# A change to a kernel

A Trainium2 kernel in Tile. Each change is traced through the code before it is run; then its result is given, and at the end why.

## The inputs

From the reference program:

~~~python
D_MODEL = 2048
BATCH = 1
SEQ = 256
DEPTH = 1
D_MIX = D_MODEL
ATTN_WIDTH = D_MIX // 2
HGRN_WIDTH = D_MIX - ATTN_WIDTH
ATTN_HEAD_DIM = 128
N_ATTN_HEADS = ATTN_WIDTH // ATTN_HEAD_DIM
HGRN_HEAD_DIM = 128
N_HGRN_HEADS = HGRN_WIDTH // HGRN_HEAD_DIM
IN_COLS = 3 * ATTN_WIDTH + 4 * HGRN_WIDTH
MOBA_BLOCK = 256
MOBA_TOPK = 3
MOBA_Q_BLOCK = 64
HGRN_CHUNK = 64
N_GROUPS = 4
EXPERTS_PER_GROUP = 4
N_EXPERTS = N_GROUPS * EXPERTS_PER_GROUP
TOPK_IN_GROUP = 2
D_EXPERT = D_MODEL // 2
RMS_EPS = 1e-6
kernel_name = "hymba_moba_hgrn2_hmoe_block"
_drawn_inputs = setup_inputs
def setup_inputs(seed: int = 0) -> dict:
    key = jax.random.key(seed)
    ks = jax.random.split(key, 16)
    f32 = jnp.float32
    def nrm(k, shape, scale):
        return jax.random.normal(k, shape, f32) * scale
    return {
        "x": nrm(ks[0], (BATCH, SEQ, D_MODEL), 1.0),
        "norm_mix_g": 1.0 + nrm(ks[1], (DEPTH, D_MODEL), 0.02),
        "w_in": nrm(ks[2], (DEPTH, D_MODEL, IN_COLS), D_MODEL ** -0.5),
        "hgrn_lb_logits": nrm(ks[3], (DEPTH + 1, HGRN_WIDTH), 0.5),
        "hgrn_out_norm_g": 1.0 + nrm(ks[4], (DEPTH, HGRN_HEAD_DIM), 0.02),
        "w_out": nrm(ks[5], (DEPTH, D_MIX, D_MODEL), D_MIX ** -0.5),
        "norm_ffn_g": 1.0 + nrm(ks[6], (DEPTH, D_MODEL), 0.02),
        "w_group_router": nrm(ks[7], (DEPTH, D_MODEL, N_GROUPS), D_MODEL ** -0.5),
        "b_group_router": nrm(ks[8], (DEPTH, N_GROUPS), 0.01),
        "w_expert_router": nrm(ks[9], (DEPTH, N_GROUPS, D_MODEL, EXPERTS_PER_GROUP), D_MODEL ** -0.5),
        "b_expert_router": nrm(ks[10], (DEPTH, N_GROUPS, EXPERTS_PER_GROUP), 0.01),
        "w_gate": nrm(ks[11], (DEPTH, N_EXPERTS, D_MODEL, D_EXPERT), D_MODEL ** -0.5),
        "w_up": nrm(ks[12], (DEPTH, N_EXPERTS, D_MODEL, D_EXPERT), D_MODEL ** -0.5),
        "w_down": nrm(ks[13], (DEPTH, N_EXPERTS, D_EXPERT, D_MODEL), D_EXPERT ** -0.5),
        "final_norm_g": 1.0 + nrm(ks[14], (D_MODEL,), 0.02),
    }
def setup_inputs(seed=0):
    import zlib
    import numpy as np
    out = dict(_drawn_inputs(seed))
    spreads = {}
    factors = {'hgrn_out_norm_g': 3.393,
     'b_group_router': 6.41,
     'b_expert_router': 21.365,
     'final_norm_g': 7.759,
     'norm_ffn_g': 4.038}
    for name, (base, spread) in spreads.items():
        noise = np.random.default_rng([zlib.crc32(name.encode()), seed]).standard_normal(out[name].shape)
        drawn = base * np.exp(spread * noise) if base else spread * noise
        out[name] = __import__('jax').numpy.asarray(drawn.astype(out[name].dtype))
    for name, factor in factors.items():
        out[name] = (out[name] * factor).astype(out[name].dtype)
    return out
~~~

## The kernel

This version passes the check below.

~~~python
from collections import deque
from contextlib import ExitStack
import concourse.bass as bass
import concourse.tile as tile
from concourse import mybir
from concourse.bass import ds
from concourse._compat import with_exitstack
F32 = mybir.dt.float32
F32R = mybir.dt.float32r
BF16 = mybir.dt.bfloat16
I32 = mybir.dt.int32
U8 = mybir.dt.uint8
AF = mybir.ActivationFunctionType
ALU = mybir.AluOpType
AX = mybir.AxisListType
PSUM = bass.MemoryType.PSUM
P = 128
T = 256
NT = 2
D = 2048
NC = D // P
H = 8
DH = 128
NG = 4
NE = 16
DE = 1024
CAP = 64
EPS = 1e-6
SCALE = DH ** -0.5
FAR = 1000.0
LEVELS = (1, 2, 4, 8, 16, 32, 64)
@with_exitstack
def hybrid_block_kernel(
    ctx: ExitStack,
    tc: tile.TileContext,
    x, norm_mix_g, w_in, hgrn_lb_logits, hgrn_out_norm_g, w_out, norm_ffn_g,
    w_group_router, b_group_router, w_expert_router, b_expert_router,
    w_gate, w_up, w_down, final_norm_g,
    out,
):
    nc = tc.nc
    mm = nc.tensor.matmul
    V = nc.vector
    S = nc.scalar
    cst = ctx.enter_context(tc.tile_pool(name="cst", bufs=1, side="left"))
    xpool = ctx.enter_context(tc.tile_pool(name="xpool", bufs=1, side="left"))
    cm = tc.alloc_tile_pool(name="cm", bufs=1, side="right")
    arena = ctx.enter_context(tc.tile_pool(name="arena", bufs=1, side="left"))
    pm = tc.alloc_tile_pool(name="pm", bufs=1, space=PSUM)
    def area(s, shape, dtype=F32, name="ar"):
        return arena.tile(shape, dtype, name=name, tag=f"a{s}")
    def pair(s, name):
        t = area(s, [P, 2, 1024], name=name)
        return t[:, 0], t[:, 1]
    def pbig():
        return pm.tile([P, 1024], F32, name="pp", tag="pp", bufs=2)
    def psmall():
        return pm.tile([P, 512], F32, name="pw", tag="pw", bufs=3)
    w_in_v = w_in[0].rearrange("(c p) f -> p c f", p=P)
    w_out_v = w_out[0].rearrange("(c p) f -> p c f", p=P)
    in_cols = []
    for g in range(2):
        in_cols += [1024 + 512 * g, 512 * g, 2048 + 512 * g]
    for g in range(2):
        in_cols += [4096 + 512 * g, 3072 + 512 * g, 5120 + 512 * g, 6144 + 512 * g]
    wseq = [(w_in_v, c, 4, col) for col in in_cols for c in range(0, NC, 4)]
    half0 = [(512 * b, 512) for b in range(4)]
    half1 = half0[:3] + [(1536, 256), (1792, 256)]
    for c0, blocks in ((0, half0), (8, half1)):
        wseq += [(w_out_v, c0 + c, 2048 // w, col) for col, w in blocks
                 for c in range(0, 8, 2048 // w)]
    raws = {}
    lastraw = None
    def issue_raw(i):
        nonlocal lastraw
        if i < len(wseq):
            src, c, k, col = wseq[i]
            w = 2048 // k
            raw = area(17 + i % 2, [P, k, w], name="raw")
            for h in ((0, k // 2), (k // 2, k)) if i == 0 else ((0, k),):
                lastraw = nc.sync.dma_start(
                    out=raw[:, h[0]:h[1]], in_=src[:, c + h[0]:c + h[1], col:col + w]).ins
            raws[i] = raw
    X = xpool.tile([P, NT, D], F32, name="X")
    xv = x[0].rearrange("(n p) d -> p n d", p=P)
    grow = cm.tile([16, P], F32, name="grow")
    S.dma_start(out=grow, in_=norm_mix_g.rearrange("o (c p) -> (o c) p", p=P))
    rows = cm.tile([32, P], F32, name="rows")
    frow = cst.tile([16, P], F32, name="frow")
    def load_x(q):
        nc.sync.dma_start(out=X[:, :, q * 512:(q + 1) * 512], in_=xv[:, :, q * 512:(q + 1) * 512])
    load_x(0)
    issue_raw(0)
    load_x(1)
    issue_raw(1)
    load_x(2)
    load_x(3)
    S.dma_start(out=rows[0:16], in_=norm_ffn_g.rearrange("o (c p) -> (o c) p", p=P))
    S.dma_start(out=rows[16:32], in_=hgrn_lb_logits.rearrange("a (h p) -> (a h) p", p=P))
    S.dma_start(out=frow, in_=final_norm_g.rearrange("(c p) -> c p", p=P))
    ident = cst.tile([P, P], F32, name="ident")
    nc.gpsimd.memset(ident, 1.0)
    nc.gpsimd.affine_select(out=ident, in_=ident, compare_op=ALU.is_equal, fill=0.0,
                            base=0, pattern=[[-1, P]], channel_multiplier=1)
    ones_f = cm.tile([P, 1], F32, name="ones_f")
    nc.gpsimd.memset(ones_f, 1.0)
    masks = {}
    for m in LEVELS[:5]:
        nb = 64 // m
        mf = cm.tile([P, nb, m], F32, name="mf", tag="mf", bufs=2)
        nc.gpsimd.memset(mf, 1.0)
        nc.gpsimd.affine_select(out=mf, in_=mf, compare_op=ALU.is_ge, fill=0.0, base=0,
                                pattern=[[-2 * m, nb], [0, m]], channel_multiplier=1)
        nc.gpsimd.affine_select(out=mf, in_=mf, compare_op=ALU.is_ge, fill=0.0, base=m - 1,
                                pattern=[[2 * m, nb], [0, m]], channel_multiplier=-1)
        mk = cm.tile([P, nb, m], U8, name=f"mask{m}")
        nc.gpsimd.tensor_copy(mk, mf)
        masks[m] = mk
    dist0 = cm.tile([P, P], F32, name="dist0")
    dist1 = cm.tile([P, T], F32, name="dist1")
    for dt_, n in ((dist0, 0), (dist1, 1)):
        w = P * (n + 1)
        nc.gpsimd.iota(dt_, pattern=[[1, w]], base=-P * n, channel_multiplier=-1,
                       allow_small_or_imprecise_dtypes=True)
        nc.gpsimd.affine_select(out=dt_, in_=dt_, compare_op=ALU.is_ge, fill=-1e37,
                                base=P * n, pattern=[[-1, w]], channel_multiplier=1)
    slot = cst.tile([P, P], F32, name="slot")
    nc.gpsimd.iota(slot.rearrange("p (a s) -> p a s", a=2), pattern=[[0, 2], [1, CAP]],
                   base=-int(FAR), channel_multiplier=0, allow_small_or_imprecise_dtypes=True)
    before = cst.tile([P, P], BF16, name="before")
    nc.gpsimd.memset(before, 1.0)
    nc.gpsimd.affine_select(out=before, in_=before, compare_op=ALU.is_ge, fill=0.0,
                            base=-1, pattern=[[1, P]], channel_multiplier=-1)
    ones = cst.tile([P, P], BF16, name="ones")
    nc.gpsimd.memset(ones, 1.0)
    fold = cst.tile([P, 20], F32, name="fold")
    nc.gpsimd.memset(fold, 0.0)
    for j in range(4):
        nc.gpsimd.affine_select(out=fold, in_=fold, compare_op=ALU.not_equal, fill=1.0,
                                base=-32 * j, pattern=[[-1, 20]], channel_multiplier=1)
    rev = cst.tile([P, 4], F32, name="rev")
    nc.gpsimd.iota(rev, pattern=[[-1, 4]], base=4, channel_multiplier=0,
                   allow_small_or_imprecise_dtypes=True)
    ssq = cst.tile([P, NT, 5], F32, name="ssq")
    rf = cst.tile([P, NT], F32, name="rf")
    nc.gpsimd.memset(rf, 1.0)
    rin = cm.tile([P, NT], F32, name="rin")
    def rstd(dst, src, width):
        V.tensor_scalar(dst, src, 1.0 / width, EPS, ALU.mult, ALU.add)
        V.reciprocal(dst, dst)
        S.activation(dst, dst, AF.Sqrt)
    hTh = [area(0 + i, [P, 8, T], F32R, name="hTh") for i in range(2)]
    hTl = [area(2 + i, [P, 8, T], F32R, name="hTl") for i in range(2)]
    oTh = [area(4 + i, [P, 8, T], F32R, name="oTh") for i in range(2)]
    oTl = [area(6 + i, [P, 8, T], F32R, name="oTl") for i in range(2)]
    cols = cst.tile([P, 48], F32, name="cols")
    gmix = cols[:, 0:16]
    gffn = cols[:, 16:32]
    def columns(dst, src, k):
        pc = psmall()
        nc.tensor.transpose(pc[:, :k], src, ident[:k, :k])
        V.tensor_copy(dst, pc[:, :k])
    columns(gmix, grow, 16)
    bgq = deque()
    def step(k=1):
        while k and bgq:
            try:
                next(bgq[0])
                k -= 1
            except StopIteration:
                bgq.popleft()
    def drain():
        while bgq:
            step()
    pieces = [(e, kind, i) for e in range(NE) for kind in range(3) for i in range(8)]
    first = [15, 16, 10, 11, 0, 1, 2, 3, 12, 13, 9, 14, 8, 4, 6, 17, 18, 5, 7, 19, 20, 21]
    NSLOT = len(first)
    alias = first[13:16]
    cycle = [s for s in first if s not in alias]
    loaded = {}
    nxt = 0
    def slot_of(idx):
        return first[idx] if idx < NSLOT else cycle[(idx - NSLOT) % len(cycle)]
    def load():
        nonlocal nxt
        e, kind, i = pieces[nxt]
        wt = area(slot_of(nxt), [P, 2048], name="wt")
        if kind < 2:
            src = (w_gate, w_up)[kind][0, e].rearrange("(c p) f -> p c f", p=P)
            nc.sync.dma_start(out=wt.rearrange("p (a b) -> p a b", a=2),
                              in_=src[:, 2 * i:2 * i + 2, :])
        elif e < NE - 1:
            nc.sync.dma_start(out=wt, in_=w_down[0, e, i * P:(i + 1) * P, :])
        else:
            b, hf = i // 2, i % 2
            k = 4 if b < 3 else 2
            for a in range(0, 4, k):
                r0 = (hf * 4 + a) * P
                nc.sync.dma_start(
                    out=wt.rearrange("p (a b) -> p a b", a=4)[:, a:a + k],
                    in_=w_down[0, e, r0:r0 + k * P, b * 512:(b + 1) * 512].rearrange(
                        "(c p) f -> p c f", p=P))
        loaded[nxt] = wt
        nxt += 1
    unit = 0
    ahead = {12, 20, 100, 104}
    ahead |= {112 + u for u in (1, 3, 6, 8, 11, 13, 16, 18, 21, 23, 26, 30)}
    def units():
        nonlocal unit
        i = unit // 2
        raw = raws.pop(i)
        k = raw.shape[1] // 2
        for hf in range(2):
            t = area(19 + unit % 3, [P, 2, k, 1024 // k], F32R, name="whl")
            S.activation(t[:, 0], raw[:, k * hf:k * hf + k], AF.Copy)
            V.tensor_tensor(t[:, 1], raw[:, k * hf:k * hf + k], t[:, 0].bitcast(F32),
                            ALU.subtract)
            if hf == 1:
                issue_raw(i + 2)
            if unit in ahead:
                with tc.issue_after(lastraw):
                    load()
            unit += 1
            yield t[:, 0], t[:, 1]
    def proj_t(hook=None):
        pp = pbig()
        for c4 in range(0, NC, 4):
            for c2, (hi, lo) in enumerate(units()):
                c = c4 + 2 * c2
                if hook:
                    hook(c)
                for k in range(2):
                    ah, al = hTh[c // 8][:, c % 8 + k], hTl[c // 8][:, c % 8 + k]
                    for j in range(4):
                        cs = slice(j * P, (j + 1) * P)
                        o = pp[:, j * T:(j + 1) * T]
                        st = c == 0 and k == 0
                        sp = c == NC - 2 and k == 1
                        mm(o, hi[:, k, cs], ah, start=st and j % 2 == 0, stop=False,
                           skip_group_check=True)
                        mm(o, hi[:, k, cs], al, start=False, stop=False, skip_group_check=True)
                        mm(o, lo[:, k, cs], ah, start=False, stop=sp, skip_group_check=True)
                step()
        return pp.rearrange("p (h t) -> p h t", h=4)
    def proj_n(aTh, aTl, c0=0, c1=NC, w=512):
        pp = pbig().rearrange("p (n f) -> p n f", n=2)[:, :, 0:w]
        c = c0
        while c < c1:
            for hi, lo in units():
                for k in range(1024 // w):
                    for n in range(NT):
                        ts = slice(n * P, (n + 1) * P)
                        ah, al = aTh[c // 8][:, c % 8, ts], aTl[c // 8][:, c % 8, ts]
                        mm(pp[:, n], ah, hi[:, k], start=c == c0, stop=False)
                        mm(pp[:, n], ah, lo[:, k], start=False, stop=False)
                        mm(pp[:, n], al, hi[:, k], start=False, stop=c == c1 - 1)
                    c += 1
                step()
        return pp
    h_last = [None]
    def h_chunks(c):
        pt = psmall().rearrange("p (k t) -> p k t", k=2)
        for k in range(2):
            for n in range(NT):
                nc.tensor.transpose(pt[:, k, n * P:(n + 1) * P],
                                    X[:, n, (c + k) * P:(c + k + 1) * P], ident)
        for k in range(2):
            dh, dl = hTh[c // 8][:, c % 8 + k], hTl[c // 8][:, c % 8 + k]
            h_last[0] = S.activation(dh, pt[:, k], AF.Copy, scale=gmix[:, c + k:c + k + 1]).ins
            V.scalar_tensor_tensor(dl, pt[:, k], gmix[:, c + k:c + k + 1], dh.bitcast(F32),
                                   ALU.mult, ALU.subtract)
    rB = cm.tile([P, T], F32, name="rB")
    dg = cm.tile([P, NT, P], F32, name="dg")
    lb = cm.tile([P, H], F32, name="lb")
    lbc = cm.tile([P, H], F32, name="lbc")
    gno = cm.tile([P, DH], F32, name="gno")
    bias = cst.tile([P, 20], F32, name="bias")
    wr = cm.tile([P, NC, 32], F32, name="wr")
    nc.gpsimd.memset(wr, 0.0)
    gfr = cm.tile([P, NC], F32, name="gfr")
    def early():
        for i in range(4):
            for n in range(NT):
                with tc.issue_after(h_last[0]):
                    jk = cst.tile([P, 512], BF16, name="jk", tag="jk", bufs=1)
                    S.activation(jk, X[:, n, i * 512:(i + 1) * 512], AF.Square,
                                 accum_out=ssq[:, n, i:i + 1])
        V.tensor_reduce(rin, ssq[:, :, 0:4], AX.X, ALU.add)
        rstd(rin, rin, D)
        yield
        for n in range(NT):
            V.tensor_scalar(dg[:, n], ident, rin[:, n:n + 1], None, ALU.mult)
        pr_ = psmall()
        mm(pr_[:, :T], ones_f.to_broadcast([P, P]), dg.rearrange("p n t -> p (n t)"), start=True, stop=True)
        V.tensor_copy(rB, pr_[:, :T])
        yield
        columns(cols[:, 16:48], rows, 32)
        lbm = cm.tile([P, H], F32, name="lbm")
        lbe = cm.tile([P, 2, H], F32, name="lbe")
        V.tensor_tensor(lbm, cols[:, 32:40], cols[:, 40:48], ALU.max)
        for a in range(2):
            V.tensor_tensor(lbe[:, a], cols[:, 32 + 8 * a:40 + 8 * a], lbm, ALU.subtract)
        S.activation(lbe, lbe, AF.Exp)
        V.tensor_tensor(lbm, lbe[:, 0], lbe[:, 1], ALU.add)
        V.reciprocal(lbm, lbm)
        V.tensor_tensor(lb, lbe[:, 0], lbm, ALU.mult)
        V.tensor_scalar(lbc, lb, -1.0, 1.0, ALU.mult, ALU.add)
        yield
        with tc.issue_after(lastraw):
            nc.sync.dma_start(out=gno, in_=hgrn_out_norm_g[0:1, :].to_broadcast([P, DH]))
            nc.sync.dma_start(out=bias[:, :NE], in_=b_expert_router.rearrange(
                "o g e -> o (g e)").to_broadcast([P, NE]))
            nc.sync.dma_start(out=bias[:, NE:],
                              in_=b_group_router[0:1, :].to_broadcast([P, NG]))
        yield
        for col, w in half1:
            j, c = w // P, col // P
            with tc.issue_after(lastraw):
                nc.sync.dma_start(out=gfr[:, c:c + j], in_=norm_ffn_g[0, col:col + w].rearrange(
                    "(p j) -> p j", j=j))
                nc.sync.dma_start(out=wr[:, c:c + j, NE:NE + NG],
                                  in_=w_group_router[0, col:col + w, :].rearrange(
                                      "(p j) g -> p j g", j=j))
                for g in range(NG):
                    nc.sync.dma_start(
                        out=wr[:, c:c + j, 4 * g:4 * g + 4],
                        in_=w_expert_router[0, g, col:col + w, :].rearrange(
                            "(p j) e -> p j e", j=j))
            yield
        V.tensor_tensor(wr, wr, gfr.unsqueeze(2).to_broadcast([P, NC, 32]), ALU.mult)
        yield
    rBh = rB.unsqueeze(1).to_broadcast([P, 4, T])
    def hgrn(f, k, q, AT, sc, later):
        for h2 in range(2):
            pa = psmall().rearrange("p (a t) -> p a t", a=4)
            for a in range(4):
                h, n = 2 * h2 + a // 2, a % 2
                ts = slice(n * P, (n + 1) * P)
                mm(pa[:, a], k[:, h, ts], q[:, h, ts], start=True, stop=True)
            V.tensor_tensor(AT[:, 2 * h2:2 * h2 + 2].rearrange("p h n t -> p (h n) t"), pa,
                            ident.unsqueeze(1).to_broadcast([P, 4, P]), ALU.mult)
        V.tensor_tensor(q, q, f, ALU.mult)
        yield
        G = f
        go = 0
        for m in LEVELS:
            pa = psmall().rearrange("p (a j) -> p a j", a=8)
            for h in range(4):
                for n in range(NT):
                    ts = slice(n * P, (n + 1) * P)
                    if m < 32:
                        mm(pa[:, 2 * h + n], k[:, h, ts],
                           q[:, h, ts].rearrange("p (b z m) -> p b z m", z=2, m=m)[:, :, 1],
                           start=True, stop=True)
                    else:
                        for s in range(0, P, 2 * m):
                            c = n * P + s
                            mm(pa[s:s + m, 2 * h + n, 0:m], k[:, h, c:c + m],
                               q[:, h, c + m:c + 2 * m], start=True, stop=True)
            nbt = T // (2 * m)
            Gp = G.rearrange("p h (b z) -> p (h b) z", z=2)
            kk = k.rearrange("p h (b z m) -> p (h b) z m", z=2, m=m)
            qq = q.rearrange("p h (b z m) -> p (h b) z m", z=2, m=m)
            V.tensor_tensor(qq[:, :, 1], qq[:, :, 1],
                            Gp[:, :, 0:1].to_broadcast([P, 4 * nbt, m]), ALU.mult)
            V.tensor_tensor(kk[:, :, 0], kk[:, :, 0],
                            Gp[:, :, 1:2].to_broadcast([P, 4 * nbt, m]), ALU.mult)
            if m < 64:
                G2 = sc[:, go:go + 4 * nbt].rearrange("p (h b) -> p h b", h=4)
                go += 4 * nbt
                V.tensor_tensor(G2.rearrange("p h b -> p (h b)"), Gp[:, :, 0], Gp[:, :, 1],
                                ALU.mult)
                G = G2
            if m < 32:
                V.copy_predicated(
                    AT.rearrange("p h n (b z m) -> p (h n) b z m", z=2, m=m)[:, :, :, 1],
                    masks[m].unsqueeze(1).to_broadcast([P, 8, 64 // m, m]),
                    pa.rearrange("p a (b m) -> p a b m", m=m))
            else:
                for s in range(0, P, 2 * m):
                    V.tensor_copy(AT.rearrange("p h n t -> p (h n) t")[s:s + m, :, s + m:s + 2 * m],
                                  pa[s:s + m, :, 0:m])
            yield
        off = sc[:, 1024:1536].rearrange("p (h t) -> p h t", h=4)
        pa = psmall().rearrange("p (h t) -> p h t", h=4)
        for h in range(4):
            mm(pa[:, h], k[:, h, 0:P], q[:, h, P:T], start=True, stop=True)
        S.activation(off, pa, AF.Copy)
        yield
        while "vv" not in later:
            yield
        vv = later["vv"]
        o = later["o_"]
        os_ = cm.tile([P, NT, 4], F32, name="os", tag="os", bufs=2)
        for n in range(NT):
            po = psmall().rearrange("p (h e) -> p h e", h=4)
            for h in range(4):
                hs = slice(h * DH, (h + 1) * DH)
                mm(po[:, h], AT[:, h, n], vv[:, n, hs], start=True, stop=n == 0)
                if n == 1:
                    mm(po[:, h], off[:, h], vv[:, 0, hs], start=False, stop=True)
            S.activation(o[:, n], po, AF.Copy)
            for h in range(4):
                jk = cm.tile([P, DH], BF16, name="jko", tag="jko", bufs=2)
                S.activation(jk, po[:, h], AF.Square, accum_out=os_[:, n, h:h + 1])
            yield
        rstd(os_, os_, DH)
        for n in range(NT):
            for h in range(4):
                V.scalar_tensor_tensor(o[:, n, h], o[:, n, h], os_[:, n, h:h + 1], gno,
                                       ALU.mult, ALU.mult)
        later["o"] = o
        yield
    def gate_out(g, sg, later):
        og = later["o"]
        V.tensor_tensor(og, og, sg.rearrange("p n (h e) -> p n h e", h=4), ALU.mult)
        yield
        for h2 in range(2):
            pt = psmall().rearrange("p (h t) -> p h t", h=2)
            for k in range(2):
                for n in range(NT):
                    nc.tensor.transpose(pt[:, k, n * P:(n + 1) * P], og[:, n, 2 * h2 + k], ident)
            cs = slice(4 * g + 2 * h2, 4 * g + 2 * h2 + 2)
            S.activation(oTh[1][:, cs], pt, AF.Copy)
            V.tensor_tensor(oTl[1][:, cs], pt, oTh[1][:, cs].bitcast(F32), ALU.subtract)
            yield
    def attention(g, qT, kT, s1, sc, later):
        s0 = sc[:, 0:512].rearrange("p (h t) -> p h t", h=4)
        slopes = [2.0 ** (-8.0 * (4 * g + h + 1) / H) / SCALE for h in range(4)]
        pa = psmall().rearrange("p (h t) -> p h t", h=4)
        for h in range(4):
            mm(pa[:, h], qT[:, h, 0:P], kT[:, h, 0:P], start=True, stop=True)
        for h in range(4):
            V.scalar_tensor_tensor(s0[:, h], dist0, slopes[h], pa[:, h], ALU.mult, ALU.add)
        yield
        for h2 in range(2):
            pa = psmall().rearrange("p (h t) -> p h t", h=2)
            for k in range(2):
                h = 2 * h2 + k
                mm(pa[:, k], qT[:, h, P:T], kT[:, h], start=True, stop=True)
            for k in range(2):
                h = 2 * h2 + k
                V.scalar_tensor_tensor(s1[:, h], dist1, slopes[h], pa[:, k], ALU.mult, ALU.add)
            yield
        mx = cm.tile([P, 8], F32, name="mx", tag="mx", bufs=2)
        sm = cm.tile([P, 8], F32, name="sm", tag="sm", bufs=2)
        V.tensor_reduce(mx[:, 0:4], s0, AX.X, ALU.max)
        V.tensor_reduce(mx[:, 4:8], s1, AX.X, ALU.max)
        V.tensor_scalar(mx, mx, -SCALE, None, ALU.mult)
        for n, s in ((0, s0), (1, s1)):
            for h in range(4):
                i = 4 * n + h
                S.activation(s[:, h], s[:, h], AF.Exp, bias=mx[:, i:i + 1], scale=SCALE,
                             accum_out=sm[:, i:i + 1])
        yield
        V.reciprocal(sm, sm)
        for n, s in ((0, s0), (1, s1)):
            for h in range(4):
                i = 4 * n + h
                V.tensor_scalar(s[:, h], s[:, h], sm[:, i:i + 1], None, ALU.mult)
        yield
        while "vA" not in later:
            yield
        vA = later["vA"]
        for h2 in range(2):
            po = psmall().rearrange("p (h t) -> p h t", h=2)
            for k in range(2):
                h = 2 * h2 + k
                pT = sc[:, 512 + 384 * h:896 + 384 * h].rearrange("p (b t) -> p b t", b=3)
                pa = psmall().rearrange("p (b t) -> p b t", b=4)
                nc.tensor.transpose(pa[:, 0], s0[:, h], ident)
                nc.tensor.transpose(pa[:, 1], s1[:, h, 0:P], ident)
                nc.tensor.transpose(pa[:, 2], s1[:, h, P:T], ident)
                S.activation(pT, pa[:, 0:3], AF.Copy)
                yield
                hs = slice(h * DH, (h + 1) * DH)
                mm(po[:, k], vA[:, 0, hs], pT[:, 0:2].rearrange("p b t -> p (b t)"),
                   start=k == 0, stop=False, skip_group_check=True)
                mm(po[:, k, P:T], vA[:, 1, hs], pT[:, 2], start=False, stop=k == 1,
                   skip_group_check=True)
            cs = slice(4 * g + 2 * h2, 4 * g + 2 * h2 + 2)
            S.activation(oTh[0][:, cs], po, AF.Copy)
            V.tensor_tensor(oTl[0][:, cs], po, oTh[0][:, cs].bitcast(F32), ALU.subtract)
            yield
    def heads(t):
        return t.rearrange("p (h t) -> p h t", h=4)
    def tiles(t):
        return t.rearrange("p (n f) -> p n f", n=NT)
    def att_block(g, a, hook=None):
        later = {}
        kT, qT = map(heads, pair(a[0], "kq"))
        vA, s1 = pair(a[1], "vs")
        vA, s1 = tiles(vA), heads(s1)
        ps = proj_t(hook)
        if hook:
            bgq.append(early())
            step(2)
        V.tensor_tensor(kT, ps, rBh, ALU.mult)
        ps = proj_t()
        V.tensor_tensor(qT, ps, rBh, ALU.mult)
        bgq.append(attention(g, qT, kT, s1, area(a[2], [P, 2048], name="asc"), later))
        ps = proj_n(hTh, hTl)
        for n in range(NT):
            S.activation(vA[:, n], ps[:, n], AF.Copy, scale=rin[:, n:n + 1])
        later["vA"] = vA
    def rec_block(g, a):
        later = {}
        f, k = map(heads, pair(a[0], "fk"))
        ps = proj_t()
        V.tensor_tensor(f, ps, rBh, ALU.mult)
        S.activation(f, f, AF.Sigmoid)
        for h in range(4):
            hh = 4 * g + h
            V.tensor_scalar(f[:, h], f[:, h], lbc[:, hh:hh + 1], lb[:, hh:hh + 1],
                            ALU.mult, ALU.add)
        V.tensor_scalar(k, f, -1.0, 1.0, ALU.mult, ALU.add)
        ps = proj_t()
        q, qs = map(heads, pair(a[1], "qq"))
        V.tensor_tensor(q, ps, rBh, ALU.mult)
        S.activation(qs, q, AF.Sigmoid)
        V.tensor_tensor(q, q, qs, ALU.mult)
        AT, vv = pair(a[2], "av")
        AT = AT.rearrange("p (h n t) -> p h n t", h=4, n=NT)
        vv = tiles(vv)
        o, sg = pair(a[3], "os")
        later["o_"] = o.rearrange("p (n h e) -> p n h e", n=NT, h=4)
        bgq.append(hgrn(f, k, q, AT, area(a[4], [P, 1536], name="rsc"), later))
        ps = proj_n(hTh, hTl)
        for n in range(NT):
            S.activation(vv[:, n], ps[:, n], AF.Copy, scale=rin[:, n:n + 1])
        later["vv"] = vv
        ps = proj_n(hTh, hTl)
        sg = tiles(sg)
        for n in range(NT):
            S.activation(sg[:, n], ps[:, n], AF.Sigmoid, scale=rin[:, n:n + 1])
            V.scalar_tensor_tensor(sg[:, n], ps[:, n], rin[:, n:n + 1], sg[:, n],
                                   ALU.mult, ALU.mult)
        bgq.append(gate_out(g, sg, later))
    att_block(0, (8, 9, 10), h_chunks)
    att_block(1, (11, 12, 13))
    rec_block(0, (14, 8, 9, 10, 11))
    rec_block(1, (12, 13, 14, 8, 9))
    pl = pm.tile([P, T], F32, name="pl")
    x2 = X
    def out_block(b, col, w, pp, last):
        bs = slice(col, col + w)
        for n in range(NT):
            V.tensor_tensor(x2[:, n, bs], x2[:, n, bs], pp[:, n], ALU.add)
            if last:
                jk = cst.tile([P, 512], BF16, name="jk", tag="jk", bufs=1)
                S.activation(jk[:, 0:w], x2[:, n, bs], AF.Square, accum_out=ssq[:, n, b:b + 1])
        yield
        if not last:
            return
        k = w // P
        for n in range(NT):
            xT = cm.tile([P, 4, P], F32, name="xT")
            pt = psmall().rearrange("p (j t) -> p j t", j=4)
            for j in range(k):
                nc.tensor.transpose(
                    pt[:, j], x2[:, n, bs].rearrange("p (q j) -> p j q", j=k)[:, j], ident)
            V.tensor_copy(xT[:, 0:k], pt[:, 0:k])
            yield
            for j in range(k):
                mm(pl[32 * j:32 * j + 32, n * P:(n + 1) * P], wr[:, col // P + j], xT[:, j],
                   start=b == 0 and n == 0, stop=b == (4 if j < 2 else 2),
                   skip_group_check=True)
            yield
    for hf, blocks in ((0, half0), (1, half1)):
        for b, (col, w) in enumerate(blocks):
            pp = proj_n(oTh, oTl, 8 * hf, 8 * hf + 8, w)
            bgq.append(out_block(b, col, w, pp, hf == 1))
        if hf == 0:
            S.activation(rf[:, 0:1], rf[:, 0:1], AF.Sqrt)
    drain()
    while nxt < NSLOT:
        load()
    lt = dg.rearrange("p n t -> p (n t)")
    V.tensor_copy(lt, pl)
    plt = psmall()[:, :40].rearrange("p (n e) -> p n e", n=NT)
    for n in range(NT):
        mm(plt[:, n], lt[:, n * P:(n + 1) * P], fold, start=True, stop=True)
    r2 = cst.tile([P, NT], F32, name="r2")
    V.tensor_reduce(r2, ssq, AX.X, ALU.add)
    rstd(r2, r2, D)
    Z = cst.tile([P, 5, NT, 4], F32, name="Z")
    for n in range(NT):
        V.scalar_tensor_tensor(Z[:, :, n], plt[:, n].rearrange("p (g e) -> p g e", g=5),
                               r2[:, n:n + 1], bias.rearrange("p (g e) -> p g e", g=5),
                               ALU.mult, ALU.add)
    def first_max(dst, src, m, tmp, vm, k):
        V.tensor_reduce(m, src, AX.X, ALU.max)
        V.tensor_tensor(tmp, src, m.unsqueeze(2).to_broadcast([P, k, 4]), ALU.is_equal)
        V.tensor_tensor(tmp, tmp, rev.unsqueeze(1).to_broadcast([P, k, 4]), ALU.mult)
        V.tensor_reduce(vm, tmp, AX.X, ALU.max)
        V.tensor_tensor(dst, tmp, vm.unsqueeze(2).to_broadcast([P, k, 4]), ALU.is_equal)
    Zf = Z.rearrange("p g n e -> p (g n) e")
    ma = cst.tile([P, 10], F32, name="ma")
    mb = cst.tile([P, 8], F32, name="mb")
    vm = cst.tile([P, 10], F32, name="vm")
    tmp = cst.tile([P, 10, 4], F32, name="tmp")
    M1 = cst.tile([P, 10, 4], F32, name="M1")
    M2 = cst.tile([P, 8, 4], F32, name="M2")
    E2 = cst.tile([P, 8, 4], F32, name="E2")
    V.tensor_reduce(ma, Zf, AX.X, ALU.max)
    V.tensor_tensor(Zf, Zf, ma.unsqueeze(2).to_broadcast([P, 10, 4]), ALU.subtract)
    S.activation(Zf, Zf, AF.Exp)
    first_max(M1, Zf, ma, tmp, vm, 10)
    V.scalar_tensor_tensor(E2, M1[:, 0:8], -4.0, Zf[:, 0:8], ALU.mult, ALU.add)
    first_max(M2, E2, mb, tmp[:, 0:8], vm[:, 0:8], 8)
    V.tensor_tensor(M2, M2, M1[:, 0:8], ALU.add)
    gm = M1[:, 8:10].rearrange("p n g -> p g n").unsqueeze(3).to_broadcast([P, 4, NT, 4])
    selb = cst.tile([P, 4, NT, 4], BF16, name="selb")
    V.tensor_tensor(selb, M2.rearrange("p (g n) e -> p g n e", g=4), gm, ALU.mult)
    pr = psmall()[:, :48].rearrange("p (a g e) -> p a g e", a=3, g=4)
    mm(pr[:, 0], before, selb[:, :, 0], start=True, stop=True)
    mm(pr[:, 1], ones, selb[:, :, 0], start=True, stop=False)
    mm(pr[:, 1], before, selb[:, :, 1], start=False, stop=True)
    mm(pr[:, 2], ones, selb[:, :, 0], start=True, stop=False)
    mm(pr[:, 2], ones, selb[:, :, 1], start=False, stop=True)
    rk = cst.tile([P, NT, 4, 4], F32, name="rk")
    for n in range(NT):
        V.scalar_tensor_tensor(rk[:, n], selb[:, :, n], -FAR, pr[:, n], ALU.mult, ALU.add)
    rk = rk.rearrange("p n g e -> p n (g e)")
    gs = cst.tile([P, NT], F32, name="gs")
    fac = cst.tile([P, 8], F32, name="fac")
    comb = cst.tile([P, 4, NT, 4], F32, name="comb")
    over = cst.tile([P, NT, 4, 4], F32, name="over")
    cmax = cst.tile([P, 1], F32, name="cmax")
    cmaxi = cst.tile([1, 1], I32, name="cmaxi")
    def weights_of_routes():
        V.tensor_reduce(gs, Zf[:, 8:10], AX.X, ALU.add)
        V.reciprocal(gs, gs)
        V.tensor_tensor(gs, gs, ma[:, 8:10], ALU.mult)
        V.tensor_tensor(fac, ma[:, 0:8], mb, ALU.add)
        V.reciprocal(fac, fac)
        facv = fac.rearrange("p (g n) -> p g n", g=4)
        V.tensor_tensor(facv, facv, gs.unsqueeze(1).to_broadcast([P, 4, NT]), ALU.mult)
        V.tensor_tensor(E2, Zf[:, 0:8], M2, ALU.mult)
        V.tensor_tensor(E2, E2, fac.unsqueeze(2).to_broadcast([P, 8, 4]), ALU.mult)
        V.tensor_tensor(comb, E2.rearrange("p (g n) e -> p g n e", g=4), gm, ALU.mult)
        for n in range(NT):
            V.scalar_tensor_tensor(over[:, n], pr[:, n], float(CAP), comb[:, :, n],
                                   ALU.is_ge, ALU.mult)
        V.tensor_reduce(cmax, pr[:, 2].rearrange("p g e -> p (g e)"), AX.X, ALU.max)
        V.tensor_copy(cmaxi, cmax[:1])
    cm.release()
    pm.release()
    mp = tc.alloc_tile_pool(name="mp", bufs=1, side="right")
    pq = tc.alloc_tile_pool(name="pq", bufs=1, space=PSUM)
    def advance():
        if nxt < len(pieces):
            load()
    def piece(e, kind, i):
        return loaded.pop((e * 3 + kind) * 8 + i)
    def pscr(tag="psc"):
        return pq.tile([P, 512], F32, name=tag, tag=tag, bufs=2)
    def gather(e):
        pg = mp.tile([P, NT, CAP], F32, name="pg")
        for n in range(NT):
            V.tensor_scalar(pg[:, n], slot[:, :CAP], rk[:, n, e:e + 1], r2[:, n:n + 1],
                            ALU.is_equal, ALU.mult)
        xn = mp.tile([P, 2, 512], F32, name="xn")
        for j in range(2):
            ps = pscr()
            for n in range(NT):
                for z in range(2):
                    b = 2 * j + z
                    mm(ps[64 * z:64 * z + 64], pg[:, n], x2[:, n, b * 512:(b + 1) * 512],
                       start=n == 0, stop=n == 1)
            S.activation(xn[:, j], ps, AF.Copy)
        xg = mp.tile([P, NC, CAP], F32, name="xg")
        for j in range(2):
            pt = pscr("pt").rearrange("p (q z s) -> p q z s", q=4, z=2)
            for q in range(4):
                nc.tensor.transpose(pt[:, q].rearrange("p z s -> p (z s)"),
                                    xn[:, j, q * P:(q + 1) * P], ident)
            for z in range(2):
                c0 = (2 * j + z) * 4
                V.tensor_tensor(xg[:, c0:c0 + 4], pt[:, :, z],
                                gffn[:, c0:c0 + 4].unsqueeze(2).to_broadcast([P, 4, CAP]),
                                ALU.mult)
        return xg
    def scatter_matrix(e):
        pcm = mp.tile([P, NT, P], F32, name="pcm")
        for n in range(NT):
            V.tensor_scalar(pcm[:, n], slot, rk[:, n, e:e + 1], comb[:, e // 4, n, e % 4:e % 4 + 1],
                            ALU.is_equal, ALU.mult)
        pt = pscr("pt").rearrange("p (n s) -> p n s", n=4)
        for n in range(NT):
            nc.tensor.transpose(pt[:, n], pcm[:, n], ident)
        pT = mp.tile([P, NT, P], F32, name="pT")
        V.tensor_copy(pT, pt[:, 0:2])
        return pT
    acc = [None, None]
    def scatter(e, pT, osb):
        for blk in range(4):
            lo = 64 * (blk % 2)
            bs = slice(blk * 512, (blk + 1) * 512)
            for n in range(NT):
                ps = pscr()
                mm(ps, pT[lo:lo + 64, n], osb[lo:lo + 64, blk // 2], start=True, stop=True)
                V.tensor_tensor(acc[n][:, bs], x2[:, n, bs] if e == 0 else acc[n][:, bs], ps,
                                ALU.add)
    def stream(ps, xg, e, kind):
        for i in range(8):
            wt = piece(e, kind, i)
            for k in range(2):
                c = 2 * i + k
                for z in range(2):
                    o = k * 1024 + z * 512
                    mm(ps[64 * z:64 * z + 64], xg[:, c], wt[:, o:o + 512],
                       start=c == 0, stop=c == NC - 1)
            advance()
    out_v = out[0].rearrange("(n p) d -> p n d", p=P)
    fs = cst.tile([P, NT, 4], F32, name="fs")
    xg = gather(0)
    weights_of_routes()
    pend = None
    work = None
    for e in range(NE):
        ga = pq.tile([P, 512], F32, name="ga")
        up = pq.tile([P, 512], F32, name="up")
        stream(ga, xg, e, 0)
        stream(up, xg, e, 1)
        if e == 0:
            for n in range(NT):
                acc[n] = area(alias[n], [P, D], name=f"acc{n}")
            work = area(alias[2], [P, 2048], name="work")
            osb = work[:, 0:1024].rearrange("p (j f) -> p j f", j=2)
            hid = work[:, 1024:1536]
            hT = work[:, 1536:2048].rearrange("p (j s) -> p j s", j=4)
        S.activation(hid, ga, AF.Silu)
        V.tensor_tensor(hid, hid, up, ALU.mult)
        if pend is not None:
            scatter(*pend)
        pT = scatter_matrix(e)
        if e + 1 < NE:
            xg = gather(e + 1)
        pt = pscr("pt").rearrange("p (j s) -> p j s", j=4)
        for j in range(4):
            nc.tensor.transpose(pt[:, j], hid[:, j * P:(j + 1) * P], ident)
        V.tensor_copy(hT, pt)
        pd = pq.tile([P, 2, 512], F32, name="pd")
        if e < NE - 1:
            for i in range(8):
                wt = piece(e, 2, i)
                z, j = i // 4, i % 4
                for blk in range(4):
                    lo = 64 * (blk % 2)
                    mm(pd[lo:lo + 64, blk // 2], hT[:, j, z * 64:z * 64 + 64],
                       wt[:, blk * 512:(blk + 1) * 512], start=i == 0, stop=i == 7)
                advance()
            S.activation(osb, pd, AF.Copy)
            pend = (e, pT, osb)
    base = (NE - 1) * 24
    sl = [slot_of(base + i) for i in (3, 0, 1)]
    gf = area(sl[0], [P, D], name="gf")
    y = [area(sl[1 + n], [P, D], name=f"y{n}") for n in range(NT)]
    S.activation(rf[:, 0:1], rf[:, 0:1], AF.Sqrt)
    for q in range(4):
        ps = pscr("pt").rearrange("p (c f) -> p c f", c=4)
        for c in range(4):
            mm(ps[:, c], ident[0:16, 4 * q + c:4 * q + c + 1].to_broadcast([16, P]), frow,
               start=True, stop=True)
        S.activation(gf[:, q * 512:(q + 1) * 512], ps.rearrange("p c f -> p (c f)"), AF.Copy)
    osl = osb.rearrange("p j (k f) -> p (j k) f", k=2)
    for b in range(4):
        for hf in range(2):
            wt = piece(NE - 1, 2, 2 * b + hf).rearrange("p (c f) -> p c f", c=4)
            for j in range(4):
                for z in range(2):
                    mm(pd[64 * z:64 * z + 64, b % 2, 0:256], hT[:, j, hf * 64:hf * 64 + 64],
                       wt[:, j, z * 256:(z + 1) * 256], start=hf == 0 and j == 0,
                       stop=hf == 1 and j == 3)
        S.activation(osl[:, b], pd[:, b % 2, 0:256], AF.Copy)
        bs = slice(b * 512, (b + 1) * 512)
        for z in range(2):
            ps = pscr()
            zs = slice(b * 512 + z * 256, b * 512 + z * 256 + 256)
            for n in range(NT):
                mm(ps[:, n * 256:(n + 1) * 256], pT[64 * z:64 * z + 64, n],
                   osl[64 * z:64 * z + 64, b], start=True, stop=True)
            for n in range(NT):
                V.tensor_tensor(acc[n][:, zs], acc[n][:, zs], ps[:, n * 256:(n + 1) * 256],
                                ALU.add)
        for n in range(NT):
            jk = cst.tile([P, 512], BF16, name="jk", tag="jk", bufs=1)
            S.activation(jk, acc[n][:, bs], AF.Square, accum_out=fs[:, n, b:b + 1])
            (V if b == 3 else nc.gpsimd).tensor_tensor(y[n][:, bs], acc[n][:, bs], gf[:, bs],
                                                       ALU.mult)
    V.tensor_reduce(rf, fs, AX.X, ALU.add)
    rstd(rf, rf, D)
    for hf in range(2):
        hs = slice(hf * 1024, (hf + 1) * 1024)
        V.tensor_scalar(y[0][:, hs], y[0][:, hs], rf[:, 0:1], None, ALU.mult)
        S.activation(y[1][:, hs], y[1][:, hs], AF.Copy, scale=rf[:, 1:2])
        for n in range(NT):
            nc.sync.dma_start(out=out_v[:, n, hs], in_=y[n][:, hs])
    pq.release()
    mp.release()
    overv = over.rearrange("p n g e -> p n (g e)")
    nover = nc.values_load(cmaxi[:1, :1], min_val=0, max_val=T)
    with tc.If(nover > CAP):
        with tc.tile_pool(name="ovp", bufs=1, space=PSUM) as ovp:
            free = [s for s in range(NSLOT) if s not in alias + sl]
            h2T = [area(free.pop(), [P, 8, T], name="h2T") for _ in range(2)]
            oc = cst.tile([P, NT], F32, name="oc")
            for n in range(NT):
                xs = area(free.pop(), [P, D], name="xs")
                V.tensor_scalar(xs, x2[:, n], r2[:, n:n + 1], None, ALU.mult)
                for c in range(NC):
                    pt = ovp.tile([P, P], F32, name="pt", tag="pt", bufs=2)
                    nc.tensor.transpose(pt, xs[:, c * P:(c + 1) * P], ident)
                    V.tensor_scalar(h2T[c // 8][:, c % 8, n * P:(n + 1) * P], pt,
                                    gffn[:, c:c + 1], None, ALU.mult)
            hTo = area(free.pop(), [P, 8, T], name="hTo")
            hd = area(free.pop(), [P, NT, 512], name="hd")
            wts = [area(free.pop(), [P, 4, 512], name="wto") for _ in range(4)]
            yo = [area(free.pop(), [P, D], name="yo") for _ in range(NT)]
            with tc.For_i(0, NE, 1) as e:
                wi = 0
                def rows4(src, c, c0):
                    nonlocal wi
                    wt = wts[wi % 4]
                    wi += 1
                    nc.sync.dma_start(out=wt, in_=src[0, ds(e, 1), c * P:(c + 4) * P,
                                                      c0:c0 + 512].rearrange(
                        "o (c p) f -> p (o c) f", p=P))
                    return wt
                V.tensor_copy(oc, overv[:, :, ds(e, 1)].rearrange("p n o -> p (n o)"))
                for fb in range(2):
                    for kind, src in ((0, w_gate), (1, w_up)):
                        ps = ovp.tile([P, NT, 512], F32, name="ps", tag="ps", bufs=2)
                        for c in range(0, NC, 4):
                            wt = rows4(src, c, fb * 512)
                            for k in range(4):
                                for n in range(NT):
                                    mm(ps[:, n], h2T[c // 8][:, c % 8 + k, n * P:(n + 1) * P],
                                       wt[:, k], start=c + k == 0, stop=c + k == NC - 1)
                        if kind == 0:
                            S.activation(hd, ps, AF.Silu)
                        else:
                            V.tensor_tensor(hd, hd, ps, ALU.mult)
                    for j in range(4):
                        for n in range(NT):
                            pt = ovp.tile([P, P], F32, name="pt", tag="pt", bufs=2)
                            nc.tensor.transpose(pt, hd[:, n, j * P:(j + 1) * P], ident)
                            V.tensor_copy(hTo[:, 4 * fb + j, n * P:(n + 1) * P], pt)
                for b in range(4):
                    ps = ovp.tile([P, NT, 512], F32, name="ps", tag="ps", bufs=2)
                    for c in range(0, 8, 4):
                        wt = rows4(w_down, c, b * 512)
                        for k in range(4):
                            for n in range(NT):
                                mm(ps[:, n], hTo[:, c + k, n * P:(n + 1) * P], wt[:, k],
                                   start=c + k == 0, stop=c + k == 7)
                    for n in range(NT):
                        bs = slice(b * 512, (b + 1) * 512)
                        V.scalar_tensor_tensor(acc[n][:, bs], ps[:, n], oc[:, n:n + 1],
                                               acc[n][:, bs], ALU.mult, ALU.add)
            for n in range(NT):
                S.activation(yo[n], acc[n], AF.Square, accum_out=rf[:, n:n + 1])
                rstd(rf[:, n:n + 1], rf[:, n:n + 1], D)
                V.scalar_tensor_tensor(yo[n], acc[n], rf[:, n:n + 1], gf, ALU.mult, ALU.mult)
                nc.sync.dma_start(out=out_v[:, n], in_=yo[n])
_INS = ['x', 'norm_mix_g', 'w_in', 'hgrn_lb_logits', 'hgrn_out_norm_g', 'w_out', 'norm_ffn_g',
        'w_group_router', 'b_group_router', 'w_expert_router', 'b_expert_router',
        'w_gate', 'w_up', 'w_down', 'final_norm_g']
_OUTS = [((1, 256, 2048), 'float32')]
def kernel(**inputs):
    import numpy as _np
    import concourse.bacc as _bacc
    import concourse.tile as _tile
    from concourse import mybir as _mybir
    from concourse.bass_utils import run_bass_kernel_spmd as _run
    nc = _bacc.Bacc("TRN2", target_bir_lowering=False, num_devices=1)
    arrays, args = {}, []
    for name in _INS:
        a = _np.ascontiguousarray(inputs[name])
        arrays[f"in_{name}_dram"] = a
        args.append(nc.dram_tensor(f"in_{name}_dram", a.shape, _mybir.dt.from_np(a.dtype),
                                   kind="ExternalInput").ap())
    for i, (shape, dtype) in enumerate(_OUTS):
        dt = _mybir.dt.from_np(_np.dtype(dtype))
        args.append(nc.dram_tensor(f"out_{i}_dram", shape, dt, kind="ExternalOutput").ap())
    with _tile.TileContext(nc) as tc:
        hybrid_block_kernel(tc, *args)
    r = _run(nc, [arrays], core_ids=[0])
    got = tuple(r.results[0][f"out_{i}_dram"] for i in range(len(_OUTS)))
    return got[0]
~~~

## The check

Each version is built for the chip and then run in the instruction-level simulator with its race detector on. The run must end, and the outputs must be finite and agree with the reference within bounds. A version can fail by a data race, a semaphore race, a deadlock, NaN or inf, wrong values, a read of memory that it has not written, or a refusal by the build. The simulator fills memory that was never written with NaN and refuses most reads of bytes that still belong to an earlier tile. Tile gives a tile its slot at its first write; tiles of one tag take their slots in the order in which the code first writes them, while other ready work may be reordered; a deadlock over slots is found when the kernel is built. The race detector takes semaphore waits and drains, with what follows from them, as order. Queue order serves between TensorE's matmuls and transposes, except in the row-tile case below; on another engine it does not order a compute instruction's write after an earlier compute instruction's read, whatever the distance. It also counts as data races, when nothing orders them, two engines on one PSUM bank and 32-partition quadrant, reads included; two matmuls from different row tiles of one tiling mode into one bank and quadrant; and two Pool instructions in which different Q7 cores both read or both write the same 16 partitions, the cores being counted from each operand's start partition. A wait on an engine's compute instruction covers its earlier compute instructions. Most reads of SBUF or PSUM bytes last written under another tensor's name are refused, padding included.

## Change 1, to the kernel above

~~~diff
--- before.py
+++ after.py
@@ -217,6 +217,11 @@
                             ALU.subtract)
             if hf == 1:
                 issue_raw(i + 2)
+            if small and unit > 20:
+                with tc.issue_after(lastraw):
+                    small.popleft()()
+                if not small:
+                    V.tensor_tensor(wr, wr, gfr.unsqueeze(2).to_broadcast([P, NC, 32]), ALU.mult)
             if unit in ahead:
                 with tc.issue_after(lastraw):
                     load()
@@ -306,29 +311,20 @@
         V.tensor_tensor(lb, lbe[:, 0], lbm, ALU.mult)
         V.tensor_scalar(lbc, lb, -1.0, 1.0, ALU.mult, ALU.add)
         yield
-        with tc.issue_after(lastraw):
-            nc.sync.dma_start(out=gno, in_=hgrn_out_norm_g[0:1, :].to_broadcast([P, DH]))
-            nc.sync.dma_start(out=bias[:, :NE], in_=b_expert_router.rearrange(
-                "o g e -> o (g e)").to_broadcast([P, NE]))
-            nc.sync.dma_start(out=bias[:, NE:],
-                              in_=b_group_router[0:1, :].to_broadcast([P, NG]))
-        yield
-        for col, w in half1:
-            j, c = w // P, col // P
-            with tc.issue_after(lastraw):
-                nc.sync.dma_start(out=gfr[:, c:c + j], in_=norm_ffn_g[0, col:col + w].rearrange(
-                    "(p j) -> p j", j=j))
-                nc.sync.dma_start(out=wr[:, c:c + j, NE:NE + NG],
-                                  in_=w_group_router[0, col:col + w, :].rearrange(
-                                      "(p j) g -> p j g", j=j))
-                for g in range(NG):
-                    nc.sync.dma_start(
-                        out=wr[:, c:c + j, 4 * g:4 * g + 4],
-                        in_=w_expert_router[0, g, col:col + w, :].rearrange(
-                            "(p j) e -> p j e", j=j))
-            yield
-        V.tensor_tensor(wr, wr, gfr.unsqueeze(2).to_broadcast([P, NC, 32]), ALU.mult)
-        yield
+    small = deque()
+    def later_load(dst, src):
+        small.append(lambda: nc.sync.dma_start(out=dst, in_=src))
+    later_load(gno, hgrn_out_norm_g[0:1, :].to_broadcast([P, DH]))
+    later_load(bias[:, :NE], b_expert_router.rearrange("o g e -> o (g e)").to_broadcast([P, NE]))
+    later_load(bias[:, NE:], b_group_router[0:1, :].to_broadcast([P, NG]))
+    for col, w in half1:
+        j, c = w // P, col // P
+        later_load(gfr[:, c:c + j], norm_ffn_g[0, col:col + w].rearrange("(p j) -> p j", j=j))
+        later_load(wr[:, c:c + j, NE:NE + NG],
+                   w_group_router[0, col:col + w, :].rearrange("(p j) g -> p j g", j=j))
+        for g in range(NG):
+            later_load(wr[:, c:c + j, 4 * g:4 * g + 4],
+                       w_expert_router[0, g, col:col + w, :].rearrange("(p j) e -> p j e", j=j))
     rBh = rB.unsqueeze(1).to_broadcast([P, 4, T])
     def hgrn(f, k, q, AT, sc, later):
         for h2 in range(2):
@@ -714,6 +710,17 @@
             advance()
     out_v = out[0].rearrange("(n p) d -> p n d", p=P)
     fs = cst.tile([P, NT, 4], F32, name="fs")
+    def final_gain():
+        sl = [slot_of((NE - 1) * 24 + i) for i in (5, 6, 7)]
+        gf = area(sl[0], [P, D], name="gf")
+        y = [area(sl[1 + n], [P, D], name=f"y{n}") for n in range(NT)]
+        for q in range(4):
+            ps = pscr("pt").rearrange("p (c f) -> p c f", c=4)
+            for c in range(4):
+                mm(ps[:, c], ident[0:16, 4 * q + c:4 * q + c + 1].to_broadcast([16, P]), frow,
+                   start=True, stop=True)
+            S.activation(gf[:, q * 512:(q + 1) * 512], ps.rearrange("p c f -> p (c f)"), AF.Copy)
+        return sl, gf, y
     xg = gather(0)
     weights_of_routes()
     pend = None
@@ -722,6 +729,8 @@
         ga = pq.tile([P, 512], F32, name="ga")
         up = pq.tile([P, 512], F32, name="up")
         stream(ga, xg, e, 0)
+        if e == NE - 1:
+            sl, gf, y = final_gain()
         stream(up, xg, e, 1)
         if e == 0:
             for n in range(NT):
@@ -730,7 +739,10 @@
             osb = work[:, 0:1024].rearrange("p (j f) -> p j f", j=2)
             hid = work[:, 1024:1536]
             hT = work[:, 1536:2048].rearrange("p (j s) -> p j s", j=4)
-        S.activation(hid, ga, AF.Silu)
+        silu = S.activation(hid, ga, AF.Silu).ins
+        if e == NE - 1:
+            with tc.issue_after(silu):
+                S.activation(rf[:, 0:1], rf[:, 0:1], AF.Sqrt)
         V.tensor_tensor(hid, hid, up, ALU.mult)
         if pend is not None:
             scatter(*pend)
@@ -753,17 +765,6 @@
                 advance()
             S.activation(osb, pd, AF.Copy)
             pend = (e, pT, osb)
-    base = (NE - 1) * 24
-    sl = [slot_of(base + i) for i in (3, 0, 1)]
-    gf = area(sl[0], [P, D], name="gf")
-    y = [area(sl[1 + n], [P, D], name=f"y{n}") for n in range(NT)]
-    S.activation(rf[:, 0:1], rf[:, 0:1], AF.Sqrt)
-    for q in range(4):
-        ps = pscr("pt").rearrange("p (c f) -> p c f", c=4)
-        for c in range(4):
-            mm(ps[:, c], ident[0:16, 4 * q + c:4 * q + c + 1].to_broadcast([16, P]), frow,
-               start=True, stop=True)
-        S.activation(gf[:, q * 512:(q + 1) * 512], ps.rearrange("p c f -> p (c f)"), AF.Copy)
     osl = osb.rearrange("p j (k f) -> p (j k) f", k=2)
     for b in range(4):
         for hf in range(2):
~~~

### Trace

1. Hunks in order.
- `units()`: pops one `small` closure per unit once `unit > 20` (sync DMA, ordered after `lastraw`). When the deque empties, the in-place `wr` by `gfr` multiply is traced.
- `early()`: loses the loads of `gno`, `bias`, `gfr`, `wr`, and the multiply. `small` and `later_load` hold them instead.
- `final_gain()`: the `gf`/`y` allocation, now on pieces 5, 6, 7 of expert 15, with PSUM tag `pt`.
- Loop: `final_gain()` runs between the gate and up streams of e = 15. The Sqrt on `rf[:, 0:1]` moves behind Silu with `issue_after(silu)`.
- The old block after the loop is deleted.

2. Does `small` exist when `units()` first reads it? `units()` is a generator first run from `att_block(0, ...)`, which is called below `small = deque()`. Both live in the kernel function, so the name is a closure cell filled by then. `later_load(dst, src)` makes a new frame per call, so each lambda keeps its own operands although `j`, `c` and `g` change. Late binding is not a problem.

3. Count of closures: 3 for `gno` and the two `bias` parts, then 5 entries of `half1` times (1 + 1 + 4) = 30, total 33. Unit 20 pops nothing; unit 21 pops `gno`, 22 and 23 the biases, 24 the first `gfr`, and 53 the last `wr` part. `if not small` sits inside `if small and unit > 20`, so it is true exactly once, at unit 53. A repeated multiply is excluded by the outer test.

4. Coverage: `half1` columns 0, 512, 1024 have j = 4 and c = 0, 4, 8; 1536 and 1792 have j = 2 and c = 12, 14. That fills `gfr` 0..15 and `wr` columns 0..19 for all 16 chunks. Columns 20..31 come from `nc.gpsimd.memset(wr, 0.0)`, traced earlier. The multiply therefore reads only written bytes, and the memset to DMA to VectorE order comes from tracked dependencies. The operand shapes are the old ones.

5. Do the readers come after the writers in trace order? Each projection takes 8 units. `gno` (unit 21) is first read in `hgrn`, appended after unit 63. `wr` (ready at unit 53) is first read by `out_block` with `last`, after the 112 input units and half 0 of the output projection. `bias` is read after `drain()`. `cm` is released long after unit 53. All writers precede.

6. Could a small DMA form a cycle with the raw loads? At unit 53, hf is 1 and i is 26, so `issue_raw(28)` has just been traced into slot 17. It waits for the readers of raw 26, the Copy and the subtract traced just above. The small DMA follows it on sync, and the multiply follows the DMA on VectorE. Nothing among the readers of raw 26 waits for the multiply. At an even unit such as 22, `lastraw` is the load already traced, which has the same shape. No cycle forms. Engine match: both ends of the edge are sync instructions.

7. Does removing yields from `early()` shift the background work against slot reuse? Formerly there were 10 yields: `step(2)`, then 8 in the second projection, finishing at unit 15. Now there are 3: two in `step(2)` and one at unit 8, then `bgq` empties. `attention` is appended after unit 15 in both cases, so everything later keeps its place. `lb` and `lbc` are written at unit 8, before `rec_block` at 48. `hgrn` for g = 0 runs from 64, its `gate_out` in units 80 to 82, and the `ahead` load into slot 10 is at unit 100: unchanged.

8. Slots in `final_gain`. `first` has 22 entries, `alias` is [4, 6, 17], and `cycle` has 19: [15, 16, 10, 11, 0, 1, 2, 3, 12, 13, 9, 14, 8, 18, 5, 7, 19, 20, 21]. Base is 360. Piece 365: 343 % 19 = 1, slot 16. Piece 366: slot 10. Piece 367: slot 11.
Is another piece loaded there later? The next occupants would be 384, 385, 386, and the list ends at 383. Consuming piece idx loads idx + 22, so 383 is loaded upon consuming 361, inside the gate stream. When `final_gain()` is called, all loads are traced and 365..367 have had their last matmuls traced. The `gf` write waits only for the matmuls of piece 365.

9. The old indices 3, 0, 1 mapped to slots also held by 382, 379, 380, all down pieces read in the tail. Had those stayed with the earlier call, the gf Copy would have held the `pt` tag until piece 382 was read, while `pt` is needed by `scatter_matrix(15)`. The new indices avoid exactly that.

10. PSUM at the new call: `ga` 1, `up` 1, `psc` 2, `pt` 2, `pd` 2 banks, total 8, unchanged. Four `pt` tiles use two buffers: q = 2 waits for the Copy of q = 0, whose destination is slot 16, free as in step 8. `ga` holds its finished sums in its own bank. Inside a `pt` bank the four groups are each start and stop with no later accumulation, so clearing bits over the bank (the Trainium skill's PSUM page) loses nothing. `ident[0:16, ...]` broadcast and `frow`, both K = 16, are SBUF operands starting at partition 0, and both were written at the start.

11. Silu and Sqrt: `.ins` of an activation is what `h_last` already uses. The edge is ScalarE to ScalarE. `rf[:, 0:1]` was memset to 1.0 and rooted once, so it stays 1; `V.tensor_reduce(rf, fs, ...)` overwrites it later with a tracked dependency. Nothing ahead of Silu needs this instruction. Values are not affected.

12. Names after the loop: `sl`, `gf` and `y` are bound in iteration 15. `y[0]` and `y[1]` are first written in the tail, in slots 10 and 11, with the gate pieces as the last prior occupants. All column blocks b = 0..3 are written before the output scaling reads them.

13. Overflow branch: `free` excludes [4, 6, 17] and [16, 10, 11], leaving 16 slots. It pops 2 + 2 + 1 + 1 + 4 + 2 = 12. `acc` (4, 6) and `gf` (16) stay intact for the final multiply. Old pieces in the popped slots have all been read by then.

14. Weighing: no fault was met. The riskiest new access is the early `gf` write into a cycle slot during expert 15. It is closed by `slot_of((NE - 1) * 24 + i) for i in (5, 6, 7)`, the last pieces in those slots and already consumed. The second risk, `wr` scaled too early or twice, is closed by the nested `if not small`. The forecast is that the version will pass.

Verdict before the run: it passes the check (chance of passing: 93 in 100).

### Result

The version passed the check.

## Why change 1 passed

A near version deadlocked:

~~~text
DeadlockException: Deadlock detected!
Tile pt_7624 (needed by I-7625, InstMatmult from kernel.py::720) is waiting for a slot of tag 'pt' (without tag= or offset=, a tile's tag is its name) of pool 'pq' (bufs=2); all of that tag's slots are held by pt_7612, pt_7618.
Tile gf_7609 (needed by I-7617, InstActivation from kernel.py::722) is waiting for a slot of tag 'a21' of pool 'arena' (bufs=1); all of that tag's slots are held by wt_7575.
If the tiles on a line above must be live at the same time, raise bufs= for their tag or give some of them another tag.
  line 888, in kernel: with _tile.TileContext(nc) as tc:
~~~

From that version to this one:

~~~diff
--- before.py
+++ after.py
@@ -712,5 +712,5 @@
     fs = cst.tile([P, NT, 4], F32, name="fs")
     def final_gain():
-        sl = [slot_of((NE - 1) * 24 + i) for i in (3, 0, 1)]
+        sl = [slot_of((NE - 1) * 24 + i) for i in (5, 6, 7)]
         gf = area(sl[0], [P, D], name="gf")
         y = [area(sl[1 + n], [P, D], name=f"y{n}") for n in range(NT)]
~~~

The place that could most easily break is the early `gf`. `final_gain()` is now traced between the two streams of expert 15, and the Copy of q = 0 must free its `pt` buffer before q = 2 can start.

Pieces are loaded 22 ahead, but a slot of `cycle` recurs every 19. When the call is traced, every load up to piece 383 is already traced. With `(3, 0, 1)`, piece 363 gives 341 % 19 = 18, slot 21, which piece 382 takes next. Piece 382 is a down piece, read only in the tail.

The near run's message shows this: `gf_7609` waits for `a21`, held by `wt_7575` (likely piece 382), while `pt_7612` and `pt_7618` hold the tag that `pt_7624` needs. The tail needs `hT`, whose transposes take later `pt` tiles. Those cannot go ahead of `pt_7624`, so piece 382 is never read.

`for i in (5, 6, 7)` gives slots 16, 10 and 11. Their next pieces would be 384 to 386, and the list ends at 383, so `gf` waits only for the gate matmuls of piece 365. The old block stood in the tail with `(3, 0, 1)` and was safe there, because it was traced after all transposes of `hid`. The deciding rule, that tiles of one tag take slots in order of first write, comes from the stated Tile behaviour and the message.

On a chip. No chip run of this version is shown, and a pass in the simulator leaves that open.

The trace in hindsight. The forecast was right. Steps 8 and 9 decided it: 343 % 19 = 1 gives slot 16 for piece 365, and indices 3, 0, 1 give slots 21, 7 and 19, whose next pieces are 382, 379 and 380. Step 9 foretold the deadlock that the near run reports, down to the `pt` tag.

The other counts hold on recounting: 33 closures over units 21 to 53, 8 PSUM banks, and 16 free slots against 12 popped.

The pass settles for the simulator that the moved loads, the single scaling of `wr` and the moved Sqrt are sound. No step rested on left-out lines. The overflow branch is read from the code only, and no printed result shows it being taken.

To carry over. When a tile in a rotating slot is allocated earlier in the trace, compute which prefetched pieces already claim that slot and whether their reads depend on a PSUM tag that the new tile's producer is holding.
